# A change to a kernel

A Trainium2 kernel in raw Bass. Each change is traced through the code before it is run; then its result is given, and at the end why.

## The inputs

From the reference program:

~~~python
D_MODEL = 1024
BATCH = 1
SEQ = 256
DEPTH = 1
PLE_DIM = 256
CONV_WIDTH = D_MODEL // 2
CONV_HEADS = 8
CONV_K = 3
SGU_WIDTH = D_MODEL // 2
SGU_HEADS = 8
SGU_HEAD_DIM = SGU_WIDTH // SGU_HEADS
CHUNK = 128
MIX_WIDTH = CONV_WIDTH + SGU_WIDTH
IN_PROJ_WIDTH = 3 * CONV_WIDTH + 2 * SGU_WIDTH
N_GROUPS = 4
EXPERTS_PER_GROUP = 8
TOP_K_INNER = 2
D_EXPERT = D_MODEL // 2
EPS = 1e-6
CHUNK_2 = 64
CONV_DIM = D_MODEL // 2
CONV_WIDTH_2 = 31
N_HEADS = 8
HEAD_DIM = 64
ATT_DIM = N_HEADS * HEAD_DIM
QBLOCK = 128
D_FF = ((8 * D_MODEL + 3 * 256 - 1) // (3 * 256)) * 256
IN_COLS = 2 * CONV_DIM + 3 * ATT_DIM + 2 * D_MODEL
_drawn_inputs = setup_inputs
def setup_inputs(seed=0):
    out = dict(first_inputs(seed))
    for name, value in second_inputs(seed + 1).items():
        if name != "x":
            out[name + "_2"] = value
    return out
def setup_inputs(seed=0):
    import zlib
    import numpy as np
    out = dict(_drawn_inputs(seed))
    spreads = {}
    factors = {'b_group': 2.791,
     'b_router': 3.754,
     'g_ple': 6.17,
     'conv_ln_b_2': 5.093,
     'b_conv_branch_2': 2.992}
    for name, (base, spread) in spreads.items():
        noise = np.random.default_rng([zlib.crc32(name.encode()), seed]).standard_normal(out[name].shape)
        drawn = base * np.exp(spread * noise) if base else spread * noise
        out[name] = __import__('jax').numpy.asarray(drawn.astype(out[name].dtype))
    for name, factor in factors.items():
        out[name] = (out[name] * factor).astype(out[name].dtype)
    return out
~~~

## The kernel

This version passes the check below. Parts that the changes do not touch are left out, as marked.

~~~python
from contextlib import ExitStack
import numpy as np
import concourse.bass as bass
from concourse import mybir
F32 = mybir.dt.float32
R32 = mybir.dt.float32r
I32 = mybir.dt.int32
ALU = mybir.AluOpType
ACT = mybir.ActivationFunctionType
AX = mybir.AxisListType.X
M, ADD, SUB, MAX = ALU.mult, ALU.add, ALU.subtract, ALU.max
T = 256
D = 1024
# ... lines 14 to 27 stand in the diff
               ("pre2", 8), ("dw_w", 124), ("dw_b", 4), ("ln_g", 4), ("ln_b", 4), ("b_cb", 8), ("post2", 8),
               ("fpre2", 8)):
    VEC[_n] = _at
    _at += _w
N_VEC = _at
def moe_order():
    return [(k, 2 * q + r) for q in range(NP) for k in "gud" for r in range(2)]
# ... lines 35 to 42 left out
class Sig:
    def __init__(self, sem, keys, base=0):
        self.sem, self.keys, self.base, self.done = sem, list(keys), base, 0
# ... lines 46 to 48 left out
    def then(self, keys):
        later = Sig(self.sem, keys, self.base + len(self.keys))
        later.earlier = self
        return later
    def at(self, *key):
        return self.sem, self.n[key if len(key) != 1 else key[0]]
    def up(self, *key):
        key = key if len(key) != 1 else key[0]
        assert self.earlier is None or self.earlier.done == len(self.earlier.keys), (key, self.earlier.keys)
        assert self.done < len(self.keys) and self.keys[self.done] == key, (key, self.keys[self.done:self.done + 1])
        self.done += 1
        return self.sem, 1
class Chain:
    def __init__(self, sem):
        self.sem, self.n = sem, 0
    def up(self):
        self.n += 1
        return self.sem, 1
    def at(self):
        return self.sem, self.n
def build(nc, dr, out_ap):
    ctx = ExitStack()
    with ctx:
        def sem(name):
            return ctx.enter_context(nc.semaphore(name))
        def sig(name, keys):
            return Sig(sem(name), keys)
        ring = ctx.enter_context(nc.sbuf_tensor("ring", [128, RING, SLOT], F32))
        ring_at = nc.sbuf_base - 4 * RING * SLOT
# ... lines 78 to 83 stand in the diff
        NAR = 22528
        arena = ctx.enter_context(nc.sbuf_tensor("arena", [128, NAR], F32))
        arena_at = nc.sbuf_base - 4 * NAR
        ps = [ctx.enter_context(nc.psum_tensor(f"ps{i}", [128, 512], F32)) for i in range(8)]
        def A(at, *shape):
            n = 1
            for s in shape:
                n *= s
            assert at + n <= NAR, (at, n)
            v = arena[:, at:at + n]
            if len(shape) == 2:
                v = v.rearrange("p (a b) -> p a b", a=shape[0])
            elif len(shape) == 3:
                v = v.rearrange("p (a b c) -> p a b c", a=shape[0], b=shape[1])
            return v
        def rounded(name, at, *shape):
            return nc.alloc_sbuf_tensor_at(name, [128, *shape], R32, offset=arena_at + 4 * at)
        ident = cst[:, C_ID:C_ID + 128]
        U = cst[:, C_U:C_U + 128]
        tri = cst[:, C_TRI:C_TRI + 128]
# ... lines 104 to 109 stand in the diff
        order = stream()
        index = {k: i for i, k in enumerate(order)}
        moe_at = {k: i for i, k in enumerate(moe_order())}
        ring_sem = [sem(f"ring{i}") for i in range(10)]
        s_half = sem("half")
# ... lines 115 to 123 left out
        def slot(*key):
            return view(place[index[key]][0])
        def loaded(*key):
            k, n = place[index[key]]
            return ring_sem[k], 16 * n
# ... lines 129 to 173 left out
        gu = sig("gu", [(q, k) for q in range(NP) for k in "gu"])
# ... lines 175 to 185 left out
        def split_hi(e, n):
            for i in range(split_to["act"], min(n, len(pieces))):
# ... lines 188 to 190 left out
                elif j == 0:
                    e.wait_ge(*loaded(name, m))
# ... lines 193 to 197 left out
                e.activation(wh(i), raw_piece(i), ACT.Copy).then_inc(*hi.up(i))
            split_to["act"] = max(split_to["act"], min(n, len(pieces)))
        def split_lo(e, n):
            for i in range(split_to["dve"], min(n, len(pieces))):
                e.wait_ge(*hi.at(i))
                e.tensor_tensor(wl(i), raw_piece(i), wh(i), SUB).then_inc(*lo.up(i))
            split_to["dve"] = max(split_to["dve"], min(n, len(pieces)))
        def mm(e, o, l, r, first, final):
            return e.matmul(o, l, r, start=first, stop=final, skip_group_check=True)
        def three(e, out, name, n, j, xh, xl, ready=None, cn=8, sub=None):
# ... lines 208 to 218 left out
            k.then_inc(*proj.up(name, n, j if sub is None else 2 * j + sub))
# ... lines 220 to 236 left out
        def mean(e, out, src, w, ready, key):
            n = len(ready)
            for c in range(n):
                e.wait_ge(*ready[c])
                k = mm(e, out, w, src[:, c, :], c == 0, c == n - 1)
            k.then_inc(*means.up(key))
        means = sig("means", ["r1", "r3", "r4", "r5", "mu", "var", "r6", "r7"])
        roots = sig("roots", ["r1", "rt", "vv", "r2", "r3", "r4", "r45", "rs", "r6", "r7", "o0", "o1"])
        recips = sig("recips", ["r1", "rt", "vv", "r2", "r3", "r4", "r45", "rs", "r6", "r7", "o0", "o1"])
        def root(e, key, dst, src):
            e.activation(dst, src, ACT.Sqrt, bias=eps[:, 0:1]).then_inc(*roots.up(key))
# ... lines 248 to 261 stand in the diff
        Z = A(o + 2048, 4, 258)
        CR = A(o + 3080, 4, 256)
# ... lines 264 to 270 stand in the diff
        MIXH, MIXL = rounded("mix_h", 6144, 8, 256), rounded("mix_l", 4096, 8, 256)
        LB = SM[:, 0:36]
        RT, VS, VM, VV, R2 = (SM[:, x:x + 2] for x in (40, 42, 44, 46, 48))
        R2P = SM[:, 704:708].rearrange("p (n i) -> p n i", n=2)
        wsv = WS[:, 0:4, :].rearrange("p a (h t) -> p (a h) t", h=2)
# ... lines 276 to 279 left out
        u_ = sig("u", range(4))
# ... lines 281 to 284 left out
        cgate = sig("cgate", range(4))
        zx = sig("zx", range(4))
        conv = sig("conv", range(4))
        sgu = sig("sgu", range(4))
        mixed = sig("mixed", range(4))
        mix_h = xg_h.then([4, 5, 6, 7, 0, 1, 2, 3])
        bgate = sig("bgate", range(4))
        mix = xg.then([4, 5, 6, 7, 0, 1, 2, 3])
        wrg = sig("wrg", range(8))
        x1 = sig("x1", [(0, 0), (0, 1), (1, 0), (1, 1)])
        turned = sig("turned", range(4))
# ... lines 296 to 301 stand in the diff
        def mixer_pe(e):
            for j in range(4):
                three(e, ps[3 + j][:, 0:256], "in1", 0, j, XGH, XGL, xg if j == 0 else None)
# ... lines 305 to 316 left out
            for j in range(4):
                e.wait_ge(*u_.at(j))
# ... lines 319 to 321 left out
            for j in range(4):
                b = 3 + j
                e.wait_ge(*zx.at(j))
# ... lines 325 to 329 left out
                k.then_inc(*sgu.up(j))
            for j in range(4):
                e.wait_ge(*cgate.at(j))
                three(e, ps[CB[j]][:, 0:256], "in1", 4, j, XGH, XGL)
        def out1_pe(e):
# ... lines 335 to 337 left out
            def turn(n):
                e.wait_ge(*x1.at(n, 1))
                for q in (2 * n, 2 * n + 1):
                    e.wait_ge(*mixed.at(q))
                    for cc in range(2):
                        for i in range(2):
                            k = e.transpose(ps[3 + q][:, (cc * 2 + i) * 128:(cc * 2 + i) * 128 + 128],
                                            XK[:, i, (2 * q + cc) * 128:(2 * q + cc) * 128 + 128], ident)
                    k.then_inc(*turned.up(q))
# ... lines 347 to 363 left out
        def mixer_dve(e):
# ... lines 365 to 400 left out
            for j in range(4):
                e.wait_ge(*proj.at("in1", 2, j))
                e.tensor_tensor(CR[:, j, :], ps[CB[j]][:, 0:256], R2B, M).then_inc(*cgate.up(j))
                split_lo(e, j + 15)
            for j in range(4):
                z = Z[:, j, 2:258]
                e.wait_ge(*proj.at("in1", 3, j))
                e.wait_ge(*cgate.at(j))
                e.tensor_tensor(z, ps[3 + j][:, 0:256], CR[:, j, :], M).then_inc(*zx.up(j))
                e.wait_ge(*zx.at(j))
                e.tensor_scalar(CR[:, j, :], z, vcol("w_conv", 8 + j), None, M).then_inc(*vc.up())
                for k in (1, 0):
                    e.wait_ge(*vc.at())
                    e.scalar_tensor_tensor(out=CR[:, j, :], in0=Z[:, j, k:k + 256], scalar=vcol("w_conv", 4 * k + j),
                                           in1=CR[:, j, :], op0=M, op1=ADD).then_inc(*vc.up())
                e.wait_ge(*vc.at())
                e.tensor_tensor(CR[:, j, :], CR[:, j, :], R1B, M).then_inc(*conv.up(j))
                split_lo(e, j + 19)
            e.wait_ge(l_bb, 32)
            for j in range(4):
                mj = Z[:, j, 2:258]
                mx = mj.rearrange("p (i t) -> p i t", i=2)
                e.wait_ge(*sgu.at(j))
                e.wait_ge(*conv.at(j))
                e.scalar_tensor_tensor(out=mx[:, 0, :], in0=ps[3 + j][:, 0:128], scalar=vcol("g_sgu", j),
                                       in1=BB[:, j, :], op0=M, op1=ADD).then_inc(*vc.up())
                e.scalar_tensor_tensor(out=mx[:, 1, :], in0=ps[3 + j][:, 128:256], scalar=vcol("g_sgu", j),
                                       in1=BB[:, j, :], op0=M, op1=ADD).then_inc(*vc.up())
# ... lines 429 to 431 left out
            for j in range(4):
                e.wait_ge(*mix_h.at(4 + j))
                e.tensor_tensor(MIXL[:, 4 + j, :], Z[:, j, 2:258], MIXH[:, 4 + j, :], SUB).then_inc(*mix.up(4 + j))
            for j in range(4):
# ... lines 436 to 438 left out
                e.tensor_tensor(MIXL[:, j, :], CR[:, j, :], MIXH[:, j, :], SUB).then_inc(*mix.up(j))
# ... lines 440 to 443 left out
        def out1_dve(e):
            e.wait_ge(l_wr, 16)
            for c in range(8):
                e.tensor_scalar(wr[:, c, :], wr[:, c, :], vcol("g_ffn", c), None, M).then_inc(*wrg.up(c))
            def part(n, i):
                x = XK[:, i, n * 512:n * 512 + 512]
                e.wait_ge(*proj.at("out1", n, i))
                e.tensor_tensor(x, x, ps[CB[2 * n + i]][:, :], ADD).then_inc(*x1.up(n, i))
            def copied(q):
                e.wait_ge(*turned.at(q))
# ... lines 454 to 456 left out
            part(0, 0)
            part(0, 1)
            part(1, 0)
# ... lines 460 to 465 stand in the diff
        r2sum = sig("r2sum", [0])
        def mixer_act(e):
            e.preload_act_table_set("sqrt_and_others")
            e.wait_ge(l_xT, 16)
            e.wait_ge(l_vec, 16)
            for c in range(8):
                e.activation(XGH[:, c, :], XT[:, c, :], ACT.Copy, scale=vcol("g_mix", c)).then_inc(*xg_h.up(c))
# ... lines 473 to 478 left out
            for i in range(2):
                if i:
                    e.wait_ge(*ac.at())
                e.activation(VG.rearrange("p a b -> p (a b)"), XK[:, i, :], ACT.Square, scale=1.0 / 32,
                             accum_out=RT[:, i:i + 1]).then_inc(*ac.up())
            e.wait_ge(*ac.at())
            root(e, "rt", RT, RT)
            for j in range(4):
                e.wait_ge(*u_.at(j))
                e.activation(UG[:, j, :], UG[:, j, :], ACT.Gelu_apprx_tanh).then_inc(*gelu_u.up(j))
            split_hi(e, 12)
            e.wait_ge(*recips.at("rt"))
# ... lines 491 to 502 left out
            for j in range(4):
                e.wait_ge(*mixed.at(j))
                e.activation(MIXH[:, 4 + j, :], Z[:, j, 2:258], ACT.Copy).then_inc(*mix_h.up(4 + j))
            for j in range(4):
                e.wait_ge(*bgate.at(j))
                e.activation(MIXH[:, j, :], CR[:, j, :], ACT.Copy).then_inc(*mix_h.up(j))
                split_hi(e, j + 23)
        def out1_act(e):
            def copied(q):
                e.wait_ge(*turned.at(q))
                e.activation(XT[:, 2 * q:2 * q + 2, :].rearrange("p a b -> p (a b)"), ps[3 + q][:, :],
                             ACT.Copy).then_inc(*xT1_a.up(q))
            def squares(n):
                for i in range(2):
                    e.wait_ge(*x1.at(n, i))
                    if n or i:
                        e.wait_ge(*s2.at(n, 0) if i else s2.at(n - 1, 1))
                    e.activation(CR[:, 0:2, :].rearrange("p a b -> p (a b)"), XK[:, i, n * 512:n * 512 + 512],
                                 ACT.Square, scale=1.0 / 32, accum_out=R2P[:, n, i:i + 1]).then_inc(*s2.up(n, i))
            split_hi(e, FIRST)
# ... lines 523 to 528 stand in the diff
            root(e, "r2", R2, R2)
        def mixer_pool(e):
# ... lines 531 to 536 left out
        at = [50]
        def small(n):
            v = SM[:, at[0]:at[0] + n]
            at[0] += n
            assert at[0] <= 704
            return v
# ... lines 543 to 550 left out
        v1, oh1, e1min = small(2), two(8), small(2)
        e2 = two(8)
        v2, oh2, e2min = small(2), two(8), small(2)
        dv, ex = small(2), small(2)
        inb = two(8)
        mask = small(64).rearrange("p (i g e) -> p i g e", i=2, g=4)
        mk = mask.rearrange("p i g e -> p i (g e)")
        pos = two(32)
        cm = small(1)
# ... lines 560 to 571 stand in the diff
        logit = sig("logit", range(2))
        def route_pe(e):
            e.wait_ge(*masked.at(0))
            mm(e, ps[3][:, 0:32], U, mk[:, 0, :], True, True)
            mm(e, ps[3][:, 32:64], U, mk[:, 1, :], True, False)
            mm(e, ps[3][:, 32:64], one, mk[:, 0, :], False, True)
            mm(e, ps[3][:, 64:96], one, mk[:, 0, :], True, False)
            mm(e, ps[3][:, 64:96], one, mk[:, 1, :], False, True).then_inc(*counted.up(0))
        def route_act(e):
            e.preload_act_table_set("exp_and_others")
            e.wait_ge(*gmax.at("neg"))
# ... lines 583 to 593 stand in the diff
                e.tensor_reduce(mx, src, AX, ALU.max).then_inc(*vc.up())
                e.wait_ge(*vc.at())
                e.tensor_tensor(eq, src, mx.unsqueeze(2).to_broadcast([128, 2, n]), ALU.is_equal).then_inc(*vc.up())
# ... lines 597 to 601 left out
                e.tensor_tensor(eq, i8, mn.unsqueeze(2).to_broadcast([128, 2, n]), ALU.is_equal).then_inc(*vc.up())
            e.wait_ge(*lg.at(0))
            e.wait_ge(l_lb, 16)
            e.wait_ge(*recips.at("r2"))
            for i in range(2):
                e.scalar_tensor_tensor(out=LG[:, i, :], in0=ps[3 + i][:, 0:36], scalar=R2[:, i:i + 1], in1=LB, op0=M,
                                       op1=ADD).then_inc(*logit.up(i))
            e.wait_ge(l_cst, 16)
            e.wait_ge(*logit.at(1))
# ... lines 611 to 617 left out
            for i in range(2):
                e.tensor_reduce(es[:, i, :], em[:, i].rearrange("p g e -> p e g"), AX, ADD).then_inc(*vc.up())
# ... lines 620 to 622 left out
            e.scalar_tensor_tensor(out=e2, in0=oh1, scalar=-1e30, in1=es, op0=M, op1=ADD).then_inc(*vc.up())
            e.wait_ge(*vc.at())
            first_max(e2, 8, v2, oh2, e2min)
            e.tensor_tensor(dv, v2, v1, SUB).then_inc(*gap.up(0))
            e.wait_ge(*vc.at())
            e.tensor_tensor(inb, oh1, oh2, ADD).then_inc(*vc.up())
            e.wait_ge(*vc.at())
            for i in range(2):
# ... lines 631 to 636 stand in the diff
                                   op0=ADD, op1=M).then_inc(*vc.up())
            e.wait_ge(*vc.at())
            e.tensor_scalar(pos, pos, -1.0, None, ADD).then_inc(*slots.up(0))
            e.tensor_reduce(cm, ps[3][:, 64:96], AX, ALU.max).then_inc(*vc.up())
            e.wait_ge(*vc.at())
            e.tensor_scalar(flag[:], cm, float(CAP), None, ALU.is_gt).then_inc(*flagged.up(0))
        def combine_dve(e):
            e.wait_ge(*egap.at(0))
            e.tensor_scalar(den, ex, 1.0, None, ADD).then_inc(*vc.up())
# ... lines 646 to 656 left out
            for i in range(2):
                e.scalar_tensor_tensor(out=inn[:, i, :], in0=oh2[:, i, :], scalar=w2[:, i:i + 1], in1=inn[:, i, :],
                                       op0=M, op1=ADD).then_inc(*vc.up())
            e.wait_ge(*vc.at())
            for i in range(2):
# ... lines 662 to 752 stand in the diff
                    for f in range(4):
                        for r in range(2):
# ... lines 755 to 783 stand in the diff
                    for y in range(2):
                        for c in range(2):
                            k = mm(e, ps[PB[h]][:, y * 256:y * 256 + 256],
# ... lines 787 to 838 stand in the diff
                        e.wait_ge(*acc.at(q - 1, z))
# ... lines 840 to 869 stand in the diff
                        e.wait_ge(*ppm.at(h))
# ... lines 871 to 893 stand in the diff
        WD = A(6144 + 1024, 4, 128)
# ... lines 895 to 901 stand in the diff
        ov_gu = sig("ov_gu", [(x, j, z) for x in range(NE) for j in range(4) for z in range(2)])
        ov_s = sig("ov_s", [(x, j) for x in range(NE) for j in range(4)])
        ov_h = sig("ov_h", [(x, j, k) for x in range(NE) for j in range(4) for k in range(2)])
        ov_d = sig("ov_d", [(x, j) for x in range(NE) for j in range(8)])
        ov_y = sig("ov_y", [(x, j) for x in range(NE) for j in range(8)])
        def over(e, body):
            e.wait_ge(*flagged.at(0))
            e.wait_ge(*acc.at(NP - 1, 3))
            v = e.value_load(flag[0:1, 0:1], min_val=0, max_val=1)
            with e.If(v > 0):
# ... lines 912 to 922 stand in the diff
                k = e.transpose(ps[0][0:32, i * 128:i * 128 + 128], CO[:, i, :], ident)
            k.then_inc(*ov_x.up("co"))
            e.wait_ge(*ov_in.at("co"))
            for x in range(NE):
                if x:
                    e.wait_ge(*ov_h.at(x - 1, 3, 1))
                mm(e, ps[1][:, 0:256], ident[0:32, x:x + 1].to_broadcast([32, 128]), COT[0:32, :], True,
                   True).then_inc(*ov_b.up(x))
                for j in range(4):
                    if j:
                        e.wait_ge(*ov_h.at(x, j - 1, 1))
                    for z, key in enumerate("gu"):
                        e.wait_ge(ov_l[key], 16 * (4 * x + j + 1))
# ... lines 936 to 939 left out
                for j in range(8):
# ... lines 941 to 943 left out
                    elif x:
                        e.wait_ge(*ov_y.at(x - 1, 7))
                    for f in range(4):
# ... lines 947 to 952 stand in the diff
            e.tensor_scalar(CO, pos, float(CAP) - 0.5, None, ALU.is_ge).then_inc(*ov_in.up("cut"))
            e.wait_ge(*ov_in.at("cut"))
            e.tensor_tensor(CO, CO, cb, M).then_inc(*ov_in.up("kept"))
            e.wait_ge(*ov_x.at("co"))
            e.tensor_copy(COT[0:32, :], ps[0][0:32, 0:256]).then_inc(*ov_in.up("co"))
            for x in range(NE):
# ... lines 959 to 967 left out
                for j in range(8):
# ... lines 969 to 971 left out
                    e.tensor_tensor(XT[:, j, :], XT[:, j, :], ps[4][:, 0:256], ADD).then_inc(*ov_y.up(x, j))
        def over_act(e):
            for x in range(NE):
                for j in range(4):
                    for z, key in enumerate("gu"):
                        src = dr["moe"][moe_at[key, x]].rearrange("p (c n) -> p c n", c=8)[:, :, j * 128:j * 128 + 128]
                        if j:
# ... lines 979 to 984 stand in the diff
                        e.wait_ge(*ov_h.at(x, j - 1, 1))
                    elif x:
                        e.wait_ge(*ov_h.at(x - 1, 3, 1))
                    e.activation(OS, ps[2][:, 0:256], ACT.Silu).then_inc(*ov_s.up(x, j))
                for j in range(8):
# ... lines 990 to 992 left out
                    elif x:
# ... lines 994 to 1026 left out
        def ple_pe(e):
            for j in range(8):
# ... lines 1029 to 1033 left out
                if j >= 4:
                    if j == 4:
                        e.wait_ge(*recips.at("r3"))
# ... lines 1037 to 1041 left out
        def ple_act_2(e):
            for c in range(8):
                if c % 2 == 0:
                    e.wait_ge(*acc.at(NP - 1, c // 2))
# ... lines 1046 to 1076 left out
        def ple_dve_2(e):
# ... lines 1078 to 1082 left out
            def scale(j):
# ... lines 1084 to 1087 left out
            def add(j):
                e.wait_ge(*gate.at(j))
                e.wait_ge(*pp.at(j // 2))
                e.tensor_tensor(TM[:, j % 4, :], TM[:, j % 4, :], PP[:, j, :], M).then_inc(*gated.up(j))
                e.wait_ge(*gated.at(j))
                e.tensor_tensor(XT[:, j, :], XT[:, j, :], TM[:, j % 4, :], ADD).then_inc(*x3.up(j))
                e.wait_ge(*x3.at(j))
                e.tensor_scalar(XN[:, j, :], XT[:, j, :], vcol("g_final", j), None, M).then_inc(*xn.up(j))
# ... lines 1096 to 1498 left out
        up = mg_l.then(range(8))
# ... lines 1500 to 1575 left out
        before = {u: uses[n - 7] if n >= 7 else None for n, u in enumerate(uses)}
# ... lines 1577 to 1809 left out
def _layout(i):
# ... lines 1811 to 1818 left out
    pp = i["w_ple_proj"][0]
# ... lines 1820 to 1848 left out
    r["vec"] = np.ascontiguousarray(np.concatenate(v, 1))
    c = np.zeros((128, N_CST), np.float32)
    k = np.arange(128)
    c[:, C_ID:C_ID + 128] = np.eye(128)
    c[:, C_U:C_U + 128] = k[:, None] < k[None]
    c[:, C_TRI:C_TRI + 128] = k[:, None] >= k[None]
    nmd = np.where(k[:, None] < k[None], 0.0, -1e30)
    c[:, C_NM:C_NM + 128] = nmd
# ... lines 1857 to 1862 stand in the diff
    import concourse.bacc as bacc
    from concourse.bass_utils import run_bass_kernel_spmd
    nc = bacc.Bacc("TRN2", target_bir_lowering=False, num_devices=1, dynamic_dma_scratch_size=128)
# ... lines 1866 to 1874 left out
~~~

## The check

Each version is built for the chip and then run in the instruction-level simulator with its race detector on. The run must end, and the outputs must be finite and agree with the reference within bounds. A version can fail by a data race, a semaphore race, a deadlock, NaN or inf, wrong values, a read of memory that it has not written, or a refusal by the build. The simulator fills memory that was never written with NaN and refuses most reads of bytes that still belong to an earlier tile.

## Change 1, to the kernel above

~~~diff
--- before.py
+++ after.py
@@ -14,14 +14,15 @@
 NE = 32
 CAP = 64
 NP = NE // 2
+NQ = NE // 4
 EPS = 1e-6
 RING = 8
 N0 = 7
 N1 = N0 + 97
 SLOTS = ([0, 1, 2, 3, 8, 0, 1], [2, 3, 8, 0, 1, 9, 5, 7, 4, 6], [2, 3, 0, 1])
 SLOT = 4096
-C_ID, C_U, C_TRI, C_NM, C_IOTA, C_IX = 0, 128, 256, 384, 768, 832
-N_CST = 840
+C_ID, C_U, C_TRI, C_NM, C_IOTA, C_IX, C_SLOT = 0, 128, 256, 384, 768, 832, 840
+N_CST = 841
 VEC = {}
 _at = 0
 for _n, _w in (("g_mix", 8), ("w_conv", 12), ("g_sgu", 4), ("g_ffn", 8), ("g_ple", 8), ("g_final", 8),
@@ -78,6 +79,7 @@
         cst = ctx.enter_context(nc.sbuf_tensor("cst", [128, N_CST], F32))
         vec = ctx.enter_context(nc.sbuf_tensor("vec", [128, N_VEC], F32))
         wr = ctx.enter_context(nc.sbuf_tensor("wr", [128, 8, 36], F32))
+        SCT = nc.alloc_sbuf_tensor_at("sct", [128, 256], R32, offset=nc.sbuf_base - 4 * 8 * 36)
         ones = ctx.enter_context(nc.sbuf_tensor("ones", [128, 3, 128], F32))
         flag = ctx.enter_context(nc.sbuf_tensor("flag", [128, 1], I32))
         eps = ctx.enter_context(nc.sbuf_tensor("eps", [128, 1], F32))
@@ -104,6 +106,7 @@
         nm = cst[:, C_NM:C_NM + 384]
         iota = cst[:, C_IOTA:C_IOTA + CAP]
         ix8 = cst[:, C_IX:C_IX + 8]
+        place_of = cst[:, C_SLOT:C_SLOT + 1]
         one, inv1024, inv512 = ones[:, 0, :], ones[:, 1, :], ones[:, 2, :]
         def vcol(name, i):
             return vec[:, VEC[name] + i:VEC[name] + i + 1]
@@ -248,14 +251,15 @@
         def recip(e, key, dst):
             e.wait_ge(*roots.at(key))
             e.reciprocal(dst, dst).then_inc(*recips.up(key))
-        vc, ac, gc = Chain(sem("dve_steps")), Chain(sem("act_steps")), Chain(sem("pool_steps"))
+        vc, ac = Chain(sem("dve_steps")), Chain(sem("act_steps"))
         l_xT, l_vec, l_xk, l_bb, l_ws, l_cst, l_wr, l_pT, l_lb, l_gb = (
             sem("l_" + n) for n in ("xT", "vec", "xk", "bb", "ws", "cst", "wr", "pT", "lb", "gb"))
         s_out = sem("s_out")
         XT = A(0, 8, 256)
         XK = A(2048, 2, 1024)
         SQ0 = A(6144, 8, 256)
-        PP = A(8192, 8, 256)
+        WS = A(8192, 8, 256)
+        PP = A(4096, 8, 256)
         o = 12288
         VG = A(o, 2, 512)
         UG = A(o + 1024, 4, 256)
@@ -264,7 +268,6 @@
         BB = A(o + 4104, 4, 128)
         PT = A(o + 4864, 2, 256)
         SM = A(o + 5384, 720)
-        WS = PP
         R2B = A(9216, 256)
         R1B = A(9472, 256)
         XGH, XGL = rounded("in_h", 10240, 8, 256), rounded("in_l", 0, 8, 256)
@@ -296,6 +299,21 @@
         xT1_v, xT1_a = sig("xT1_v", [0, 2]), sig("xT1_a", [1, 3])
         s2 = sig("x1_squares", [(n, i) for n in range(2) for i in range(2)])
         lg = sig("lg", [0])
+        X1H, X1L = rounded("x1_h", 8192, 2, 1024), rounded("x1_l", 2048, 2, 1024)
+        x1_h = sig("x1_h", [(n, i) for n in range(2) for i in range(2)])
+        x1_l = sig("x1_l", [(n, i) for n in range(2) for i in range(2)])
+        def x1_hi(e, n):
+            for i in range(2):
+                e.wait_ge(*x1.at(n, i))
+                e.activation(X1H[:, i, n * 512:n * 512 + 512], XK[:, i, n * 512:n * 512 + 512],
+                             ACT.Copy).then_inc(*x1_h.up(n, i))
+        def x1_lo(e, n):
+            e.wait_ge(*turned.at(2 * n + 1))
+            for i in range(2):
+                e.wait_ge(*s2.at(n, i))
+                e.wait_ge(*x1_h.at(n, i))
+                e.tensor_tensor(X1L[:, i, n * 512:n * 512 + 512], XK[:, i, n * 512:n * 512 + 512],
+                                X1H[:, i, n * 512:n * 512 + 512], SUB).then_inc(*x1_l.up(n, i))
         def xT1(q):
             return xT1_a.at(q) if q % 2 else xT1_v.at(q)
         CB = [0, 1, 2, 7]
@@ -460,6 +478,7 @@
             copied(0)
             part(1, 1)
             copied(2)
+            x1_lo(e, 0)
             e.wait_ge(*s2.at(1, 1))
             e.tensor_tensor(R2, R2P[:, 0, :], R2P[:, 1, :], ADD).then_inc(*r2sum.up(0))
             recip(e, "r2", R2)
@@ -523,6 +542,7 @@
             copied(1)
             e.wait_ge(*mix.at(3))
             squares(0)
+            x1_hi(e, 0)
             copied(3)
             squares(1)
             e.wait_ge(*r2sum.at(0))
@@ -560,12 +580,12 @@
         comb = small(64).rearrange("p (i g e) -> p i g e", i=2, g=4)
         cb = comb.rearrange("p i g e -> p i (g e)")
         den, w1, w2, inn = small(2), small(2), small(2), two(8)
-        X1H = A(4096, 2, 1024)
+        RW = small(4).rearrange("p (k n) -> p k n", k=2)
+        GW = small(128).rearrange("p (i e n) -> p i e n", i=2, e=NE)
         gmax = sig("gmax", ["neg"])
         gexp = sig("gexp", range(2))
         gap = sig("gap", [0])
         egap = sig("egap", [0])
-        x1h_ = sig("x1h", range(2))
         masked = sig("masked", [0])
         counted = sig("counted", [0])
         flagged = sig("flagged", [0])
@@ -583,11 +603,9 @@
             for i in range(2):
                 e.activation(gex[:, i, :], GL[:, i, :], ACT.Exp, bias=ngm[:, i:i + 1],
                              accum_out=gs[:, i:i + 1]).then_inc(*gexp.up(i))
+            x1_hi(e, 1)
             e.wait_ge(*gap.at(0))
             e.activation(ex, dv, ACT.Exp).then_inc(*egap.up(0))
-            e.wait_ge(*recips.at("r2"))
-            for i in range(2):
-                e.activation(X1H[:, i, :], XK[:, i, :], ACT.Copy, scale=R2[:, i:i + 1]).then_inc(*x1h_.up(i))
         def route_dve(e):
             def first_max(src, n, mx, eq, mn):
                 i8 = ix8[:, 0:n].unsqueeze(1).to_broadcast([128, 2, n])
@@ -631,6 +649,7 @@
                 k = e.tensor_tensor(mask[:, i], inb[:, i, :].unsqueeze(1).to_broadcast([128, 4, 8]),
                                     goh[:, i, :].unsqueeze(2).to_broadcast([128, 4, 8]), M)
             k.then_inc(*masked.up(0))
+            x1_lo(e, 1)
             e.wait_ge(*counted.at(0))
             e.wait_ge(*masked.at(0))
             e.scalar_tensor_tensor(out=pos, in0=ps[3][:, 0:64].rearrange("p (i e) -> p i e", i=2), scalar=1.0, in1=mk,
@@ -662,91 +681,134 @@
                 k = e.tensor_tensor(comb[:, i], inn[:, i, :].unsqueeze(1).to_broadcast([128, 4, 8]),
                                     goh[:, i, :].unsqueeze(2).to_broadcast([128, 4, 8]), M)
             k.then_inc(*combined.up(0))
+            e.wait_ge(*combined.at(0))
+            for i in range(2):
+                e.tensor_scalar(GW[:, i, :, 1], cb[:, i, :], R2[:, i:i + 1], None, M)
+                k = e.tensor_scalar(GW[:, i, :, 0], cb[:, i, :], 0.0, R2[:, i:i + 1], M, ADD)
+            k.then_inc(*weights.up(0))
         m = o + 2048
-        YS = A(2048, 1024)
-        SB = [A(m + 256 * k, 2, 2, CAP) for k in range(2)]
-        SC = A(m + 512, 2, 2, CAP)
-        SCT = [A(x, 256) for x in (m + 768, m + 1024, 3072)]
-        SG = A(m + 1280, 512)
-        HD = A(m + 1792, 512)
-        HT = A(m + 2304, 4, 128)
-        HC = [A(6144 + 1024 * k, 8, 2 * CAP) for k in range(2)]
+        SB = rounded("sb", m, 2, 256)
+        SBF = A(m, 2, 4, CAP)
+        HD = A(m + 512, 512)
+        HT = A(m + 1024, 4, 128)
+        YH, YL = rounded("y_h", m + 1536, 512), rounded("y_l", m + 2048, 512)
+        POT = A(m + 2560, 256)
+        HC = A(6144, 8, 4 * CAP)
         assert m + 2816 <= o + 4864
         slots = sig("slots", [0])
         combined = sig("combined", [0])
-        picked = sig("picked", range(NP))
-        weighed = sig("weighed", range(NP))
-        gat = sig("gat", [(q, z) for q in range(NP) for z in range(2)])
-        hc_ = sig("hc", [(q, z) for q in range(NP) for z in range(2)])
-        b4_pe = [("sc", 0), ("sc", 1), ("h", 0)]
-        for q in range(1, NP):
-            b4_pe += ([("sc", q + 1)] if q < NP - 1 else []) + [("h", q)]
-        ctr = sig("ctr", b4_pe)
-        b4 = sig("b4", b4_pe)
+        weights = conv.then([0])
+        pos_t = sig("pos_t", ["turned"])
+        pot = sig("pot", [0])
+        picked = u_.then(range(NQ))
+        gat = sig("gat", [(g, k) for g in range(NQ) for k in range(4)])
+        hc_ = sig("hc", [(g, k) for g in range(NQ) for k in range(4)])
+        spread = sgu.then(range(NP))
+        wm = sig("wm", range(NP))
+        sct = zx.then(range(NP))
+        rw = cgate.then(range(NP))
+        ctr = sig("ctr", range(NP))
+        b4 = sig("b4", range(NP))
         silu = sig("silu", range(NP))
         hid = sig("hid", range(NP))
-        ys = sig("ys", [(q, n) for q in range(NP) for n in range(2)])
+        yh = sig("yh", [(q, n) for q in range(NP) for n in range(2)])
+        yl = sig("yl", [(q, n) for q in range(NP) for n in range(2)])
         scat = sig("scat", [(q, z) for q in range(NP) for z in range(4)])
         acc = sig("acc", [(q, z) for q in range(NP) for z in range(4)])
         pp = sig("pp", range(4))
         PB = (7, 2, 3, 7)
         ZB = [7, 5, 6, 7]
-        def after_b4(e, *key):
-            i = b4_pe.index(key)
-            if i:
-                e.wait_ge(*b4.at(*b4_pe[i - 1]))
         def moe_pe(e):
-            def gather(q):
-                e.wait_ge(*picked.at(q))
-                if q == 0:
-                    e.wait_ge(*x1h_.at(1))
-                for z in range(2):
-                    if q == 0 and z == 1:
+            def gather(g):
+                e.wait_ge(*picked.at(g))
+                if g == 0:
+                    e.wait_ge(*x1_l.at(1, 1))
+                for k in range(4):
+                    if g == 0 and k == 1:
                         e.wait_ge(*slots.at(0))
                         e.wait_ge(*flagged.at(0))
-                    if q == 3:
-                        e.wait_ge(*pp.at(1 + z))
-                    elif q:
-                        e.wait_ge(*hc_.at(q - 1, z))
-                    for c in range(4):
+                    if g == 2 and k < 2:
+                        e.wait_ge(*pp.at(1 + k))
+                    elif k >= 2:
+                        e.wait_ge(*hc_.at(g, k - 2))
+                    elif g:
+                        e.wait_ge(*hc_.at(g - 1, k + 2))
+                    if g and k == 1:
+                        e.wait_ge(*sct.at(2 * g - 1))
+                        e.wait_ge(*rw.at(2 * g))
+                    for y in range(2):
+                        c = 2 * k + y
                         for i in range(2):
-                            k = mm(e, ps[2 + z][:, c * 128:c * 128 + 128],
-                                   X1H[:, i, (4 * z + c) * 128:(4 * z + c) * 128 + 128],
-                                   SB[q % 2][:, i].rearrange("p e s -> p (e s)"), i == 0, i == 1)
-                    k.then_inc(*gat.up(q, z))
-            def turn(q):
-                e.wait_ge(*weighed.at(q))
-                after_b4(e, "sc", q)
+                            for v in (X1H, X1L):
+                                z = mm(e, ps[2 + k % 2][:, y * 256:y * 256 + 256], v[:, i, c * 128:c * 128 + 128], SB[:, i, :],
+                                       i == 0 and v is X1H, i == 1 and v is X1L)
+                    z.then_inc(*gat.up(g, k))
+            def turn_places():
+                e.wait_ge(*slots.at(0))
+                e.wait_ge(*logit.at(1))
                 for i in range(2):
-                    k = e.transpose(ps[4][:, i * 128:i * 128 + 128], SC[:, i].rearrange("p e s -> p (e s)"), ident)
-                k.then_inc(*ctr.up("sc", q))
-            def gate_up(q):
-                hc = HC[q % 2]
-                e.wait_ge(*hc_.at(q, 1))
-                for bk, key in ((0, "g"), (1, "u")):
-                    wv = [slot(key, 2 * q + r).rearrange("p (c n) -> p c n", c=8) for r in range(2)]
-                    e.wait_ge(*loaded(key, 2 * q))
-                    e.wait_ge(*loaded(key, 2 * q + 1))
+                    k = e.transpose(ps[4][0:32, i * 128:i * 128 + 128], pos[:, i, :], ident)
+                k.then_inc(*pos_t.up("turned"))
+            def weigh(q):
+                bk, at = (1, 0) if q == 0 else (3, 256)
+                if q == 0:
+                    e.wait_ge(*weights.at(0))
+                for r in range(2):
+                    for i in range(2):
+                        k = mm(e, ps[bk][64 * r:64 * r + 64, at:at + 2], SBF[:, i, 2 * (q % 2) + r, :],
+                               GW[:, i, 2 * q + r, :], i == 0, i == 1)
+                k.then_inc(*wm.up(q))
+            def places(q):
+                if q == 0:
+                    e.wait_ge(*pot.at(0))
+                    e.wait_ge(*hc_.at(0, 3))
+                elif q == 2:
+                    e.wait_ge(*pp.at(2))
+                else:
+                    e.wait_ge(*sct.at(q - 1))
+                    e.wait_ge(*rw.at(q))
+                    if q % 2 == 0:
+                        e.wait_ge(*hc_.at(q // 2, 3))
+                for r in range(2):
+                    x = 2 * q + r
+                    k = mm(e, ps[3][64 * r:64 * r + 64, 0:256], ident[0:NE, x:x + 1].to_broadcast([NE, CAP]), POT[0:NE, :], True,
+                           True)
+                k.then_inc(*spread.up(q))
+                if q + 1 < NP:
+                    if q % 2:
+                        e.wait_ge(*picked.at((q + 1) // 2))
+                    weigh(q + 1)
+            def half(q, key):
+                bk = "gu".index(key)
+                wv = [slot(key, 2 * q + r).rearrange("p (c n) -> p c n", c=8) for r in range(2)]
+                e.wait_ge(*loaded(key, 2 * q))
+                e.wait_ge(*loaded(key, 2 * q + 1))
+                if bk == 0:
+                    e.wait_ge(*hc_.at(q // 2, 0))
                     if q:
-                        e.wait_ge(*(hid if bk else silu).at(q - 1))
-                    for c in range(8):
-                        for r in range(2):
-                            k = mm(e, ps[bk][64 * r:64 * r + 64, :], hc[:, c, 64 * r:64 * r + 64], wv[r][:, c, :],
-                                   c == 0, c == 7)
-                    k.then_inc(*gu.up(q, key))
-                    if key == "g" and 1 <= q < NP - 1:
-                        turn(q + 1)
+                        e.wait_ge(*silu.at(q - 1))
+                elif q:
+                    e.wait_ge(*hid.at(q - 1))
+                else:
+                    e.wait_ge(*rw.at(0))
+                for c in range(8):
+                    if bk == 0 and c % 2 == 0:
+                        e.wait_ge(*hc_.at(q // 2, c // 2))
+                    for r in range(2):
+                        x = CAP * (2 * (q % 2) + r)
+                        k = mm(e, ps[bk][64 * r:64 * r + 64, :], HC[:, c, x:x + CAP], wv[r][:, c, :], c == 0, c == 7)
+                k.then_inc(*gu.up(q, key))
             def down_turn(q):
                 e.wait_ge(*hid.at(q))
-                after_b4(e, "h", q)
+                e.wait_ge(*(b4.at(q - 1) if q else pot.at(0)))
                 for f in range(4):
                     k = e.transpose(ps[4][:, f * 128:f * 128 + 128], HD[:, f * 128:f * 128 + 128], ident)
-                k.then_inc(*ctr.up("h", q))
+                k.then_inc(*ctr.up(q))
             def down(q):
                 wv = [slot("d", 2 * q + r).rearrange("p (c n) -> p c n", c=4) for r in range(2)]
                 e.wait_ge(*loaded("d", 2 * q))
                 e.wait_ge(*loaded("d", 2 * q + 1))
-                e.wait_ge(*b4.at("h", q))
+                e.wait_ge(*b4.at(q))
                 for n in range(2):
                     if q:
                         e.wait_ge(*acc.at(q - 1, 1 + n))
@@ -755,29 +817,27 @@
                             k = mm(e, ps[5 + n][64 * r:64 * r + 64, :], HT[:, f, 64 * r:64 * r + 64],
                                    wv[r][:, f, n * 512:n * 512 + 512], f == 0, f == 3)
                     k.then_inc(*dn.up(q, n))
-            def scatter(q):
-                e.wait_ge(*b4.at("sc", q))
-                for z in range(4):
-                    if z % 2 == 0:
-                        e.wait_ge(*ys.at(q, z // 2))
-                    if z == 1:
-                        e.wait_ge(*ys.at(q, 0))
-                    if z == 0 and q == 1:
-                        e.wait_ge(*pp.at(3))
-                    elif z == 0 and q:
+            def scatter(q, n):
+                e.wait_ge(*sct.at(q))
+                e.wait_ge(*yl.at(q, n))
+                for z in (2 * n, 2 * n + 1):
+                    if z == 0 and q:
                         e.wait_ge(*acc.at(q - 1, 3))
                     if z == 3:
                         e.wait_ge(*acc.at(q, 0))
+                        if q == 1:
+                            e.wait_ge(*pp.at(3))
                     for y in range(2):
-                        k = mm(e, ps[ZB[z]][:, y * 256:y * 256 + 256], YS[:, (2 * z + y) * 128:(2 * z + y) * 128 + 128],
-                               SCT[q % 3], True, True)
+                        f = (2 * z + y) * 128 - 512 * n
+                        mm(e, ps[ZB[z]][:, y * 256:y * 256 + 256], YH[:, f:f + 128], SCT[:, :], True, False)
+                        k = mm(e, ps[ZB[z]][:, y * 256:y * 256 + 256], YL[:, f:f + 128], SCT[:, :], False, True)
                     k.then_inc(*scat.up(q, z))
             def project_p():
                 w = slot("pproj", 0).rearrange("p (c n) -> p c n", c=4)
                 e.wait_ge(*loaded("pproj", 0))
                 e.wait_ge(l_pT, 16)
-                e.wait_ge(*acc.at(0, 3))
-                e.wait_ge(*hc_.at(2, 1))
+                e.wait_ge(*acc.at(1, 0))
+                e.wait_ge(*hc_.at(1, 3))
                 for h in range(4):
                     if h == 3:
                         e.wait_ge(*pp.at(0))
@@ -787,52 +847,65 @@
                                    w[:, c, (2 * h + y) * 128:(2 * h + y) * 128 + 128], PT[:, c, :], c == 0, c == 1)
                     k.then_inc(*ppm.up(h))
             gather(0)
+            turn_places()
             for q in range(NP):
                 if q == 2:
                     project_p()
-                gate_up(q)
+                half(q, "g")
                 if q == 0:
-                    turn(0)
-                    turn(1)
+                    weigh(0)
+                half(q, "u")
                 if q:
-                    scatter(q - 1)
+                    scatter(q - 1, 1)
                 down_turn(q)
-                if q + 1 < NP:
-                    gather(q + 1)
+                places(q)
+                if q % 2 and q + 1 < NP:
+                    gather((q + 1) // 2)
                 down(q)
-            scatter(NP - 1)
+                scatter(q, 0)
+            scatter(NP - 1, 1)
         def moe_dve(e):
-            def pick(q):
+            def pick(g):
+                if g:
+                    e.wait_ge(*gat.at(g - 1, 3))
+                    e.wait_ge(*wm.at(2 * g - 1))
+                for i in range(2):
+                    k = e.tensor_tensor(SB[:, i, :].rearrange("p (e s) -> p e s", e=4),
+                                        iota.unsqueeze(1).to_broadcast([128, 4, CAP]),
+                                        pos[:, i, 4 * g:4 * g + 4].unsqueeze(2).to_broadcast([128, 4, CAP]), ALU.is_equal)
+                k.then_inc(*picked.up(g))
+            def gathered(g):
+                if g:
+                    e.wait_ge(*gu.at(2 * g - 1, "u"))
+                for k in range(4):
+                    gain = vec[:, VEC["g_ffn"] + 2 * k:VEC["g_ffn"] + 2 * k + 2].unsqueeze(2).to_broadcast([128, 2, 256])
+                    e.wait_ge(*gat.at(g, k))
+                    e.tensor_tensor(HC[:, 2 * k:2 * k + 2, :], ps[2 + k % 2][:, :].rearrange("p (c s) -> p c s", c=2),
+                                    gain, M).then_inc(*hc_.up(g, k))
+            def weighed(q):
+                e.wait_ge(*wm.at(q))
                 if q >= 2:
-                    e.wait_ge(*gat.at(q - 2, 1))
-                for i in range(2):
-                    k = e.tensor_tensor(SB[q % 2][:, i], iota.unsqueeze(1).to_broadcast([128, 2, CAP]),
-                                        pos[:, i, 2 * q:2 * q + 2].unsqueeze(2).to_broadcast([128, 2, CAP]), ALU.is_equal)
-                k.then_inc(*picked.up(q))
-            def weigh(q):
-                e.wait_ge(*picked.at(q))
+                    e.wait_ge(*silu.at(q - 2))
+                    e.wait_ge(*hid.at(q - 2))
+                bk, at = (1, 0) if q == 0 else (3, 256)
+                e.tensor_copy(RW[:, q % 2, :], ps[bk][:, at:at + 2]).then_inc(*rw.up(q))
+            def placed(q):
+                e.wait_ge(*spread.at(q))
                 if q:
-                    e.wait_ge(*ctr.at("sc", q - 1))
-                for i in range(2):
-                    k = e.tensor_tensor(SC[:, i], SB[q % 2][:, i],
-                                        cb[:, i, 2 * q:2 * q + 2].unsqueeze(2).to_broadcast([128, 2, CAP]), M)
-                k.then_inc(*weighed.up(q))
-            def gathered(q):
-                if q >= 2:
-                    e.wait_ge(*gu.at(q - 2, "u"))
-                for z in range(2):
-                    g = vec[:, VEC["g_ffn"] + 4 * z:VEC["g_ffn"] + 4 * z + 4].unsqueeze(2).to_broadcast([128, 4, 128])
-                    e.wait_ge(*gat.at(q, z))
-                    e.tensor_tensor(HC[q % 2][:, 4 * z:4 * z + 4, :], ps[2 + z][:, :].rearrange("p (c s) -> p c s", c=4),
-                                    g, M).then_inc(*hc_.up(q, z))
+                    e.wait_ge(*scat.at(q - 1, 3))
+                else:
+                    e.wait_ge(*lg.at(0))
+                e.tensor_scalar(SCT[:, :], ps[3][:, 0:256], place_of, None, ALU.is_equal).then_inc(*sct.up(q))
             def hidden(q):
                 e.wait_ge(*silu.at(q))
                 e.wait_ge(*gu.at(q, "u"))
-                if q:
-                    e.wait_ge(*ctr.at("h", q - 1))
-                e.tensor_tensor(HD, ps[1][:, :], SG, M).then_inc(*hid.up(q))
-            def add(q):
-                for z in range(4):
+                e.scalar_tensor_tensor(out=HD, in0=ps[1][:, :], scalar=RW[:, q % 2, 1:2], in1=HD, op0=M,
+                                       op1=M).then_inc(*hid.up(q))
+            def rest(q, n):
+                e.wait_ge(*yh.at(q, n))
+                e.tensor_tensor(YL[:, :], ps[5 + n][:, :], YH[:, :], SUB).then_inc(*yl.up(q, n))
+            def add(q, n):
+                for z in (2 * n, 2 * n + 1):
                     x = XT[:, 2 * z:2 * z + 2, :].rearrange("p a b -> p (a b)")
                     e.wait_ge(*scat.at(q, z))
                     if q:
@@ -840,30 +913,27 @@
                     e.tensor_tensor(x, x, ps[ZB[z]][:, :], ADD).then_inc(*acc.up(q, z))
             e.wait_ge(*slots.at(0))
             pick(0)
+            gathered(0)
             combine_dve(e)
-            e.wait_ge(*combined.at(0))
-            gathered(0)
+            e.wait_ge(*pos_t.at("turned"))
+            e.tensor_copy(POT[0:NE, :], ps[4][0:NE, 0:256]).then_inc(*pot.up(0))
+            weighed(0)
             for q in range(NP):
+                hidden(q)
+                if q:
+                    add(q - 1, 1)
+                placed(q)
                 if q + 1 < NP:
-                    pick(q + 1)
-                    if q:
-                        weigh(q + 1)
-                if q == 0:
-                    hidden(0)
-                    weigh(0)
-                    weigh(1)
-                else:
-                    hidden(q)
-                    add(q - 1)
-                if q + 1 < NP:
-                    gathered(q + 1)
-            add(NP - 1)
+                    weighed(q + 1)
+                if q % 2 == 0 and q + 2 < NP:
+                    pick(q // 2 + 1)
+                if q % 2 and q + 1 < NP:
+                    gathered((q + 1) // 2)
+                rest(q, 0)
+                add(q, 0)
+                rest(q, 1)
+            add(NP - 1, 1)
         def moe_act(e):
-            def turned_to(q):
-                if q >= 3:
-                    e.wait_ge(*scat.at(q - 3, 3))
-                e.wait_ge(*ctr.at("sc", q))
-                e.activation(SCT[q % 3], ps[4][:, 0:256], ACT.Copy).then_inc(*b4.up("sc", q))
             for q in range(NP):
                 if q == 2:
                     for h in range(4):
@@ -871,23 +941,21 @@
                         e.activation(PP[:, 2 * h:2 * h + 2, :].rearrange("p a b -> p (a b)"), ps[PB[h]][:, :],
                                      ACT.Copy).then_inc(*pp.up(h))
                 e.wait_ge(*gu.at(q, "g"))
+                e.wait_ge(*rw.at(q))
                 if q:
-                    e.wait_ge(*hid.at(q - 1))
-                e.activation(SG, ps[0][:, :], ACT.Silu).then_inc(*silu.up(q))
-                if 1 <= q < NP - 1:
-                    turned_to(q + 1)
-                if q == 0:
-                    turned_to(0)
-                    turned_to(1)
-                e.wait_ge(*ctr.at("h", q))
+                    e.wait_ge(*ctr.at(q - 1))
+                e.activation(HD, ps[0][:, :], ACT.Silu, scale=RW[:, q % 2, 0:1]).then_inc(*silu.up(q))
+                e.wait_ge(*ctr.at(q))
                 if q:
                     e.wait_ge(*dn.at(q - 1, 1))
-                e.activation(HT.rearrange("p a b -> p (a b)"), ps[4][:, :], ACT.Copy).then_inc(*b4.up("h", q))
-                if q:
-                    e.wait_ge(*scat.at(q - 1, 3))
+                e.activation(HT.rearrange("p a b -> p (a b)"), ps[4][:, :], ACT.Copy).then_inc(*b4.up(q))
                 for n in range(2):
                     e.wait_ge(*dn.at(q, n))
-                    e.activation(YS[:, n * 512:n * 512 + 512], ps[5 + n][:, :], ACT.Copy).then_inc(*ys.up(q, n))
+                    if n:
+                        e.wait_ge(*scat.at(q, 1))
+                    elif q:
+                        e.wait_ge(*scat.at(q - 1, 3))
+                    e.activation(YH[:, :], ps[5 + n][:, :], ACT.Copy).then_inc(*yh.up(q, n))
         HO = A(10240, 8, 256)
         WG = [A(2048 + 1024 * k, 8, 128) for k in range(2)]
         OH = A(6144, 4, 256)
@@ -895,7 +963,8 @@
         OS = A(6144 + 1536, 256)
         CO = A(o, 2, 32)
         COT = A(o + 64, 256)
-        ov_in = sig("ov_in", [("x", c) for c in range(8)] + ["cut", "kept", "co"])
+        X1F = A(8192, 2, 1024)
+        ov_in = sig("ov_in", ["sum", "rows"] + [("x", c) for c in range(8)] + ["cut", "kept", "co"])
         ov_x = sig("ov_x", [("x", c) for c in range(8)] + ["co"])
         ov_b = sig("ov_b", range(NE))
         ov_l = {"g": sem("ov_lg"), "u": sem("ov_lu"), "d": sem("ov_ld")}
@@ -912,11 +981,12 @@
                 body(e)
                 e.wait_ge(*ov_y.at(NE - 1, 7))
         def over_pe(e):
+            e.wait_ge(*ov_in.at("rows"))
             for c in range(8):
                 if c:
                     e.wait_ge(*ov_in.at("x", c - 1))
                 for i in range(2):
-                    k = e.transpose(ps[0][:, i * 128:i * 128 + 128], X1H[:, i, c * 128:c * 128 + 128], ident)
+                    k = e.transpose(ps[0][:, i * 128:i * 128 + 128], X1F[:, i, c * 128:c * 128 + 128], ident)
                 k.then_inc(*ov_x.up("x", c))
             e.wait_ge(*ov_in.at("kept"))
             for i in range(2):
@@ -947,6 +1017,11 @@
                         k = mm(e, ps[4][:, 0:256], WD[:, f, :], OH[:, f, :], f == 0, f == 3)
                     k.then_inc(*ov_d.up(x, j))
         def over_dve(e):
+            e.tensor_tensor(X1F, X1H[:, :, :], X1L[:, :, :], ADD).then_inc(*ov_in.up("sum"))
+            e.wait_ge(*ov_in.at("sum"))
+            for i in range(2):
+                k = e.tensor_scalar(X1F[:, i, :], X1F[:, i, :], R2[:, i:i + 1], None, M)
+            k.then_inc(*ov_in.up("rows"))
             for c in range(8):
                 e.wait_ge(*ov_x.at("x", c))
                 e.tensor_scalar(HO[:, c, :], ps[0][:, 0:256], vcol("g_ffn", c), None, M).then_inc(*ov_in.up("x", c))
@@ -979,6 +1054,8 @@
                             e.wait_ge(*ov_gu.at(x, j - 1, 1))
                         elif x:
                             e.wait_ge(*ov_gu.at(x - 1, 3, 1))
+                        else:
+                            e.wait_ge(*ov_in.at("rows"))
                         e.dma_start(WG[z], src).then_inc(ov_l[key], 16)
                     e.wait_ge(*ov_gu.at(x, j, 0))
                     if j:
@@ -1857,6 +1934,7 @@
     c[:, C_NM + 256:C_NM + 384] = nmd
     c[:, C_IOTA:C_IOTA + CAP] = np.arange(CAP)
     c[:, C_IX:C_IX + 8] = np.arange(8) - 64.0
+    c[:, C_SLOT] = k % CAP
     r["cst"] = c
     return r
 def kernel(**inputs):
~~~

### Trace

1. The diff in order.
 - Constants: `NQ` = 8, a new `C_SLOT` column, `N_CST` 841.
 - `SCT`: a float32r tensor placed over `wr`.
 - `gc` dropped. `WS` keeps 8192, `PP` moves to 4096.
 - `X1H` at 8192 and `X1L` at 2048 (over `XK`), with `x1_hi` and `x1_lo`.
 - `RW` and `GW` in `SM`; `weights` scaled by `R2`.
 - MoE buffers `SB/SBF, HD, HT, YH, YL, POT, HC`; signals chained onto `u_, conv, sgu, zx, cgate`.
 - PE: gathers of four experts, `turn_places`, `weigh`, `places`, `half`, split `scatter`. DVE and ACT are re-ordered to match.
 - Overflow path: `X1F` rebuilt from high plus low. `_layout` fills `C_SLOT` with `k % CAP`.

2. `SCT` spans 1024 bytes inside `wr`'s 1152. Does its first write meet a read of `wr`? `placed(0)` waits `lg.at(0)`, the router logits, so the printed order closes this. Later writes wait `scat.at(q - 1, 3)`, the last read of the previous `SCT`. `place_of` comes with `cst`, which `l_cst` guards in `route_dve`.

3. `X1L` shares bytes with `XK`. `x1_lo(n)` waits `turned(2n+1)`, `s2(n,i)` and `x1_h(n,i)`: the transposes, the squares and the high copy. The subtraction is in place at equal addresses. For n=1 it stands after `masked`; ACT issues `x1_hi(1)` after `gexp` and before it waits `gap`, so no cycle arises. `X1H` covers 8192..10240, over `WS`, `R2B` and `R1B`; ACT has waited `mix.at(3)` before `x1_hi(0)`, past the mixer's printed use of them. Closed.

4. MoE layout: m = 14336. `SB` 14336..14848, `HD` to 15360, `HT` to 15872, `YH` to 16384, `YL` to 16896, `POT` to 17152 = o+4864. The ranges are disjoint, and `HC` ends at 8192. `SM` grows by 132 words; the printed `small` calls reach 473, and the unprinted ones have 231 left before 704. That total cannot be formed.

5. Chained signals: `weights` has base 4 on `conv`, so it waits for 5. `rw` and `sct` are raised by DVE, as `cgate` and `zx` were; `spread` by PE, as `sgu` was. The raisers of `u_` are not printed. `up` asserts that the earlier keys are done in build order.

6. Could the first trip hang? PE `gather(0)` waits `x1_l(1,1)`, `slots` and `flagged`, all issued by DVE before `gathered(0)`. k=2 and k=3 wait `hc_(0,0)` and `hc_(0,1)`. DVE then runs `combine_dve` and signals `weights`; PE has issued `half(0,"g")` and takes `weigh(0)` into bank 1. `rw(0)` releases both ACT's silu and `half(0,"u")`. `POT` follows `pos_t`, and `down_turn(0)` waits `pot`. No cycle.

7. A middle trip, q=3: PE runs half g, half u, `scatter(2,1)`, `down_turn(3)`, `places(3)`, `gather(2)`, `down(3)`, `scatter(3,0)`. DVE runs `hidden(3)`, `add(2,1)`, `placed(3)`, `weighed(4)`, `gathered(2)`, `rest(3,0)`, `add(3,0)`, `rest(3,1)`. `places(3)` needs `picked(2)`, made by DVE at q=2. `gather(2)` k=1 needs `sct(3)` and `rw(4)`, both issued earlier by DVE. The last trip, q=15, has no `weigh`; `scatter(15,1)` waits `yl(15,1)`, which needs `yh(15,1)` and `scat(15,1)`. It completes.

8. Banks 5, 6 and 7: `scatter` z=1 into bank 5 waits `yl(q,0)`, which follows ACT's and DVE's reads. z=2 into bank 6 waits `yl(q,1)`. `down(q)` waits `acc(q-1,1)` and `acc(q-1,2)`. Bank 7 waits `acc(q-1,3)` and `acc(q,0)`, plus `pp(3)` at q=1. These hold. Bank 4 alternates through `b4`, and starts with `pot`.

9. Values: column 0 of `GW` is `R2`, column 1 is `cb`·`R2`. The silu therefore takes the normalised gate and `hidden` multiplies by the weighted scale. `HD` is overwritten only after `ctr(q-1)`, and `RW[q%2]` only after `silu(q-2)` and `hid(q-2)`. The maths agrees with the old combine weights.

10. Bank 3 has three users: gather pieces, `places` in columns 0:256, and `weigh` in columns 256:258. The question is whether PE can write it while DVE reads it. Writes by `places(q)` wait `sct(q-1)` and `rw(q)`. Writes by `gather` at k=1 wait `sct(2g-1)` and `rw(2g)`. At q=2, `pp(2)` covers them.

11. The remaining writer is `weigh(q + 1)`, called at the end of `places(q)` right after `k.then_inc(*spread.up(q))`. For q+1 > 0 it takes `bk, at = (3, 256)` and waits for nothing itself; only odd q adds `picked((q+1)//2)`, which concerns `SB`. No `sct.at(q)` stands before it. Meanwhile DVE's `placed(q)` waits `spread.at(q)` and reads `ps[3][:, 0:256]`.

12. Is the pair ordered some other way? At q=0, spread(0) takes the semaphore to 5 (base 4 plus 1). DVE's other wait, `lg.at(0)`, is long met, and `hidden(0)` is already past, because `down_turn(0)` waited `hid(0)`. So DVE starts its 256-column read as PE starts four small matmuls into columns 256:258 on partitions 0..127. `weighed(1)` follows `placed(0)` on DVE, which orders only the later read. For q≥1 the wait on `scat(q-1,3)` is met by PE work issued before `down_turn(q)`, and `add(q-1,1)` may delay DVE a little, but nothing orders the two accesses.

13. The bytes are disjoint, yet both accesses cover the same quadrants of one 2 KiB bank. The Trainium skill's PSUM page states that a TensorE write with a VectorE read on one bank and quadrant collides even at disjoint columns, and that guarding must be by bank, not by address. This is an unordered PSUM bank conflict, recurring for each q from 0 to 14.

14. Overflow path: `X1F` is summed, scaled and signalled by `rows` before PE transposes it; the first DMA into `WG`, over `X1L`, waits `rows` as well. Nothing further arises there.

15. Weighing: layout, values and progress hold on the printed lines. The one unclosed pair is PE `weigh(q+1)` against DVE `placed(q)` on bank 3, first met at q=0. The forecast is a race report for that bank; the doubt is whether accesses at disjoint columns are reported.

Verdict before the run: it fails with a data race (chance of passing: 32 in 100).

### Result

The version read memory that it had not written, or went out of bounds.

~~~text
RuntimeError: Attempt to read data for sbuf tensor arena (id: 14) accessed memory that's potentially conflicting with
  - sb_58 (line 102, 
~~~

## Trying a fix

The read goes through `arena` (id 14); the other tensor, `sb_58`, comes from line 102, the `alloc_sbuf_tensor_at` in `rounded`, so it is likely `SB`. The rest is cut. `pick` writes the one-hots through `SB`; `weigh` reads the same 512 words through `SBF = A(m, 2, 4, CAP)`, an arena view. Those bytes still belong to `sb`. The `SBF` line set this off. `weigh` can be given a float32 one-hot written through the arena. Its 256 words per pair fit in `HD`, idle from `ctr(q - 1)` until the silu that waits `rw(q)`; the layout up to `m + 2816` is full. Filled after `placed(q)` and signalled, it also orders `weigh(q + 1)` behind the bank 3 read of steps 11 to 13. No other printed arena read meets rounded bytes that it has not rewritten.

~~~diff
--- before.py
+++ after.py
@@ -689,5 +689,5 @@
         m = o + 2048
         SB = rounded("sb", m, 2, 256)
-        SBF = A(m, 2, 4, CAP)
+        SBF = A(m + 512, 2, 2, CAP)
         HD = A(m + 512, 512)
         HT = A(m + 1024, 4, 128)
@@ -701,4 +701,5 @@
         pos_t = sig("pos_t", ["turned"])
         pot = sig("pot", [0])
+        lit = pot.then(range(NP))
         picked = u_.then(range(NQ))
         gat = sig("gat", [(g, k) for g in range(NQ) for k in range(4)])
@@ -754,7 +755,8 @@
                 if q == 0:
                     e.wait_ge(*weights.at(0))
+                e.wait_ge(*lit.at(q))
                 for r in range(2):
                     for i in range(2):
-                        k = mm(e, ps[bk][64 * r:64 * r + 64, at:at + 2], SBF[:, i, 2 * (q % 2) + r, :],
+                        k = mm(e, ps[bk][64 * r:64 * r + 64, at:at + 2], SBF[:, i, r, :],
                                GW[:, i, 2 * q + r, :], i == 0, i == 1)
                 k.then_inc(*wm.up(q))
@@ -875,4 +877,11 @@
                                         pos[:, i, 4 * g:4 * g + 4].unsqueeze(2).to_broadcast([128, 4, CAP]), ALU.is_equal)
                 k.then_inc(*picked.up(g))
+            def fill(q):
+                if q:
+                    e.wait_ge(*ctr.at(q - 1))
+                for i in range(2):
+                    k = e.tensor_tensor(SBF[:, i], iota.unsqueeze(1).to_broadcast([128, 2, CAP]),
+                                        pos[:, i, 2 * q:2 * q + 2].unsqueeze(2).to_broadcast([128, 2, CAP]), ALU.is_equal)
+                k.then_inc(*lit.up(q))
             def gathered(g):
                 if g:
@@ -918,4 +927,5 @@
             e.wait_ge(*pos_t.at("turned"))
             e.tensor_copy(POT[0:NE, :], ps[4][0:NE, 0:256]).then_inc(*pot.up(0))
+            fill(0)
             weighed(0)
             for q in range(NP):
@@ -925,4 +935,5 @@
                 placed(q)
                 if q + 1 < NP:
+                    fill(q + 1)
                     weighed(q + 1)
                 if q % 2 == 0 and q + 2 < NP:
~~~

`SBF` is now written and read through the arena. `fill` waits for the transposes of the old `HD`, `weigh` waits `lit`, and the silu waits `rw`, so the sharing of `HD` is ordered. `lit` continues `pot`'s semaphore, so none is added; its base makes `lit(0)` wait for 2. `fill(q + 1)` needs only work that PE issued before `weigh(q + 1)`, so no cycle appears. A numeric or ordering fault after this point may still show. Chance of passing: 72 in 100.

The patched version passed the check.

The pass confirms that the run met no refused read. `weigh` now reads a one-hot that `fill` wrote through the arena, which removes the refusal; the zeros and ones that it reads are the same. No run tested the bank 3 order alone, and the patched version was not run on a chip. The patch gives up the overlap of `weigh(q + 1)` with `placed(q)` and adds two DVE writes per pair. `pick`'s wait on `wm` no longer protects a read of `SB` and could go.

## Why change 1 failed

The deciding rule is in the check's text: the simulator refuses most reads of bytes that still belong to an earlier tile. Equal addresses do not make equal owners. The kernel before the change kept `SB` and `SC` both as `A(...)` views, so writer and reader had one owner.

A chip would not be harmed by the refused read: PE had waited `picked.at(0)` in `gather(0)`, and later `picked.at((q + 1) // 2)`, and 0 and 1 are exact in either dtype (not run).

The trace in hindsight. Step 4 fell short. Its sums are right and the ranges it lists are disjoint, but it listed `SB` alone. Step 1 had already named `SB/SBF` as a pair, yet no step set the two definitions side by side. Step 11 tied the `picked` wait in front of `weigh` to `SB`, but did not ask through which tensor `weigh` reads those bytes.

Steps 11 to 13 do follow from the code: nothing in the failing version orders `weigh(q + 1)` in bank 3 with the read in `placed(q)`. No run showed that fault. The patched version lacks it, because `weigh(q + 1)` waits `lit.at(q + 1)`, which DVE raises after `placed(q)`. Step 10 is wrong in its count of three users of bank 3: `project_p` also writes there, through `PB[2]`, and ACT reads that piece; the wait on `pp(2)` that the step names orders this user. Step 15 is false where it says that the layout holds and that this pair is the one left unclosed. The verdict therefore named the wrong kind of failure; `weigh(0)`, with its refused read, precedes `places(0)` on PE.

To carry over. When a change lays a second tensor over a buffer, check that each read goes through the tensor that last wrote those bytes; equal byte addresses and a correct semaphore do not satisfy this simulator's ownership check.
